# A change to a kernel

A Trainium2 kernel in Tile. Each change is traced through the code before it is run; then its result is given, and at the end why.

## The inputs

From the reference program:

~~~python
D_MODEL = 1024
BATCH = 1
SEQ = 512
DEPTH = 2
GRID_W = 64
CTX_LEN = 256
N_MIXERS = 2
HEAD_DIM = 64
NORM_EPS = 1e-6
ATTN_SCALE = HEAD_DIM ** -0.5
A_HEADS = 16
A_KV_HEADS = 4
A_GROUP = A_HEADS // A_KV_HEADS
A_WIDTH = A_HEADS * HEAD_DIM
A_KV_WIDTH = A_KV_HEADS * HEAD_DIM
A_IN = 2 * A_WIDTH + 2 * A_KV_WIDTH
ROPE_THETA = 10000.0
ROPE_AXIS_DIM = HEAD_DIM // 2
ROPE_HALF = ROPE_AXIS_DIM // 2
Q_BLOCK = 128
B_HEADS = 16
B_WIDTH = B_HEADS * HEAD_DIM
B_IN = 4 * B_WIDTH
WIN_R = 8
WIN_C = 16
N_A_LAYERS = (DEPTH + N_MIXERS - 1) // N_MIXERS
N_B_LAYERS = DEPTH // N_MIXERS
DEPTH_2 = 1
M_HEADS = 4
M_HEAD_DIM = 256
M_WIDTH = M_HEADS * M_HEAD_DIM
M_CHUNK = 64
CONV_WIDTH = 4
N_HEADS = 8
N_KV_GROUPS = 2
N_HPG = N_HEADS // N_KV_GROUPS
N_HEAD_DIM = 64
N_WIDTH = N_HEADS * N_HEAD_DIM
N_KV_WIDTH = N_KV_GROUPS * N_HEAD_DIM
CMP_BLOCK = 32
CMP_STRIDE = 16
CMP_HIDDEN = 128
SEL_BLOCK = 64
SEL_TOPK = 16
WINDOW = 512
ROPE_THETA_2 = 500000.0
ROPE_DIM = N_HEAD_DIM // 4
def setup_inputs(seed=0):
    out = dict(first_inputs(seed))
    for name, value in second_inputs(seed + 1).items():
        if name != "x":
            out[name + "_2"] = value
    return out
def setup_inputs(seed=0):
    import zlib
    import numpy as np
    out = dict(_drawn_inputs(seed))
    spreads = {}
    factors = {'ctx': 2.834,
     'norm_g': 8.0,
     'b_mod': 8.0,
     'a_q_norm_g': 8.0,
     'a_k_norm_g': 8.0,
     'b_rpb': 8.0,
     'final_norm_g': 2.75,
     'norm_g_2': 3.229,
     'conv_q_b_2': 64.0,
     'conv_k_b_2': 64.0,
     'b_igate_2': 200.0,
     'mh_norm_g_2': 6.322,
     'cmp_pos_k_2': 8.0,
     'cmp_w1_k_2': 3.198,
     'cmp_w2_k_2': 3.309,
     'cmp_pos_v_2': 7.344,
     'b_nsa_gate_2': 8.0}
    for name, (base, spread) in spreads.items():
        noise = np.random.default_rng([zlib.crc32(name.encode()), seed]).standard_normal(out[name].shape)
        drawn = base * np.exp(spread * noise) if base else spread * noise
        out[name] = __import__('jax').numpy.asarray(drawn.astype(out[name].dtype))
    for name, factor in factors.items():
        out[name] = (out[name] * factor).astype(out[name].dtype)
    return out
~~~

## The kernel

This version passes the check below. Parts that the changes do not touch are left out, as marked.

~~~python
import math
from contextlib import ExitStack
import numpy as np
import concourse.bass as bass
import concourse.tile as tile
from concourse import mybir
from concourse._compat import with_exitstack
F32 = mybir.dt.float32
F32R = mybir.dt.float32r
I32 = mybir.dt.int32
AF = mybir.ActivationFunctionType
ALU = mybir.AluOpType
AX = mybir.AxisListType
PSUM = bass.MemoryType.PSUM
T, LC, D = 512, 256, 1024
NT = T + LC
KC = D // 128
EPS = 1e-6
NEG = -1e30
SEGS = ((0, T, 0), (T, NT, 1))
VEC = {}
# ... lines 22 to 41 left out
        lo, hi = CST[name]
# ... lines 43 to 49 left out
    half = np.arange(8, dtype=np.float32)
# ... lines 51 to 59 left out
    for qt in range(4):
# ... lines 61 to 63 left out
    row, col = (tok % 8).astype(np.float32), (tok // 8).astype(np.float32)
# ... lines 65 to 69 left out
    qc, ms = p // 8, []
    for i, k0, n in ((0, 0, 24), (1, 8, 32), (3, 40, 24)):
# ... lines 72 to 78 left out
P_OFF = {}
_n = 0
for _name, _w in (("m_q", 1024), ("m_k", 1024), ("m_v", 1024), ("m_o", 1024), ("m_z", 1024), ("m_i", 4), ("m_f", 4),
                  ("n_q", 512), ("n_kc", 128), ("n_vc", 128), ("n_ks", 128), ("n_vs", 128), ("n_kw", 128),
# ... lines 83 to 94 stand in the diff
    def run(self):
        self.setup()
# ... lines 97 to 110 stand in the diff
    def v(self, name, i=0, n=1):
        lo, _ = VEC[name]
        return self.vec[:, lo + i:lo + i + n]
    def c(self, name):
        lo, hi = CST[name]
        p0 = CPART[name]
        return self.csts[p0][:, lo - p0:hi - p0]
# ... lines 118 to 123 left out
    def setup(self):
# ... lines 125 to 128 left out
        self.x0 = []
# ... lines 130 to 140 left out
        th = self.const.tile([128, KC, 2], F32, name="cth")
        nc.scalar.activation(th, self.cT, AF.Tanh, scale=0.5)
        nc.vector.scalar_tensor_tensor(cs[:, :, 0:2], th, 1.0, self.cT, op0=ALU.add, op1=ALU.mult)
# ... lines 144 to 154 stand in the diff
            for r in range(2):
                for q in range(4):
                    k = 4 * r + q
                    nc.tensor.matmul(p[32 * q:32 * q + 32, :256], self.cs[:, k, :], w[:, k, :], start=r == 0,
                                     stop=r == 1, tile_position=(0, 32 * q))
            ev = self.wp.tile([128, 256], F32, name="modev", tag="modev", bufs=1)
            nc.scalar.copy(ev, p[:, :256])
            pm = self.pt()
            for i in range(2):
                nc.tensor.matmul(pm[:, 2 * i:2 * i + 2], ev[:, i * 128:(i + 1) * 128], self.c("sel"), start=True,
                                 stop=True)
            nc.vector.tensor_tensor(self.mod[l][:, 2 * j:2 * j + 2, :],
                                    pm[:, 0:4].rearrange("p (a b) -> p a b", a=2),
                                    self.vec[:, lo + 2 * j:lo + 2 * j + 2].unsqueeze(2).to_broadcast([128, 2, 2]),
                                    op=ALU.add)
            if j == 7:
                nlo, nhi = VEC[f"ng{l}"]
# ... lines 172 to 177 stand in the diff
        return self.mod[l][:, 16 + k, w:w + 1]
    def rsqrt(self, pool, ms, n, name):
        nc = self.nc
        p = ms.shape[0]
        v = pool.tile([128, n], F32, name=name + "v", tag="rsv", bufs=2)[:p]
        nc.vector.tensor_scalar(v, ms, EPS, None, op0=ALU.add)
        y = pool.tile([128, n], F32, name=name, tag=name, bufs=2)[:p]
        yi = y.bitcast(I32)
        nc.vector.tensor_scalar(yi, v.bitcast(I32), 1, None, op0=ALU.logical_shift_right)
        nc.vector.tensor_scalar(yi, yi, -1, 0x5F3759DF, op0=ALU.mult, op1=ALU.add)
# ... lines 188 to 221 stand in the diff
        for k in range(KC):
# ... lines 223 to 229 stand in the diff
                if lo >= n:
                    continue
                nc.scalar.activation(hh[:, lo:hi], t[:, lo:hi], AF.Identity, bias=self.sh(l, k, w),
                                     scale=self.G[l][:, k, w:w + 1])
                nc.gpsimd.tensor_scalar(t[:, lo:hi], t[:, lo:hi], self.G[l][:, k, w:w + 1], self.sh(l, k, w),
                                        op0=ALU.mult, op1=ALU.add)
# ... lines 236 to 251 stand in the diff
    def mm3(self, out, w, hs, lo, hi):
# ... lines 253 to 260 left out
    def mm3t(self, out, w, hs, tok, n0=0, n=None):
        wh, wl = w
        mm = self.nc.tensor.matmul
        nk = len(hs)
        sl = slice(n0, None if n is None else n0 + n)
        for k in range(nk):
            xh, xl = hs[k]
            mm(out, tok(xh), wh[:, k, sl], start=k == 0, stop=False)
            mm(out, tok(xh), wl[:, k, sl], start=False, stop=False)
            mm(out, tok(xl), wh[:, k, sl], start=False, stop=k == nk - 1)
    def silu2(self, pool, dst, ps, n):
        th = pool.tile([128, n], F32, name="th", tag="tmp", bufs=4)
        self.nc.scalar.activation(th, ps, AF.Tanh, scale=0.5)
        self.nc.vector.scalar_tensor_tensor(dst, th, 1.0, ps, op0=ALU.add, op1=ALU.mult)
# ... lines 275 to 287 left out
            self.nc.gpsimd.dma_start(dst[s * 64:(s + 1) * 64], hl[h * 64:(h + 1) * 64, s, :n])
# ... lines 289 to 300 stand in the diff
        nc.vector.reciprocal(rc, sm)
        dg = pool.tile([128, 128], F32, name="dg", tag="dg", bufs=3)
        nc.vector.tensor_scalar(dg, self.ident, rc, gain, op0=ALU.mult, op1=ALU.mult)
        return dg
# ... lines 305 to 322 left out
    def keys_a(self, la, hs, w, KD):
        nc = self.nc
        kg = la.tile([128, NT], F32, name="kg", tag="tmp", bufs=4)
        sq = la.tile([128, NT], F32, name="sq", tag="tmp", bufs=4)
        for lo, hi, _ in SEGS:
            p = self.pj()
            self.mm3(p[:, :hi - lo], w, hs, lo, hi)
            nc.scalar.activation(kg[:, lo:hi], p[:, :hi - lo], AF.Copy, scale=self.v("kg"))
            nc.scalar.activation(sq[:, lo:hi], p[:, :hi - lo], AF.Square)
# ... lines 332 to 345 stand in the diff
        nc.vector.tensor_tensor(hl[:, 1], kg, hl[:, 0].bitcast(F32), op=ALU.subtract)
        for h in range(2):
            kd = la.tile([128, 2, NT], F32R, name="KD", tag="KD", bufs=3)
            self.dup(kd, hl, h)
            KD.append(kd)
    def layer_a(self):
        nc, tc = self.nc, self.tc
# ... lines 353 to 370 stand in the diff
            V = la.tile([128, 6, 256], F32, name="Va")
            self.keys_a(la, hs, self.half(wk, 0), KD)
            w = self.wload("a_w_in", 1280, 256)
            for i in range(6):
# ... lines 375 to 390 stand in the diff
                    p = self.pj()
                    self.mm3(p[:, :hi - lo], w, hs, lo, hi)
                    nc.scalar.activation(qg[:, lo:hi], p[:, :hi - lo], AF.Copy, scale=self.v("qg"))
# ... lines 394 to 397 left out
                rs = la.tile([128, 2, 12], F32, name="rs", tag="rs", bufs=2)
# ... lines 399 to 401 left out
                hl = la.tile([128, 2, NT], F32R, name="hl", tag="hl", bufs=1)
                nc.scalar.copy(hl[:, 0], qg)
                nc.vector.tensor_tensor(hl[:, 1], qg, hl[:, 0].bitcast(F32), op=ALU.subtract)
# ... lines 405 to 433 stand in the diff
                    for b in range(nb):
                        for h in range(2):
                            nc.tensor.matmul(o[h * 64:(h + 1) * 64, :128], V[:, k0 // 128 + b, kv * 64:(kv + 1) * 64],
# ... lines 437 to 443 stand in the diff
            for c in range(8):
                if c % 2 == 0:
                    raw = self.wload("a_w_out", c * 128, 256)
# ... lines 447 to 450 left out
                for lo, hi, s in SEGS:
                    p = self.pj()
                    self.mm3(p[:, :hi - lo], w, os_, lo, hi)
                    nc.vector.scalar_tensor_tensor(x1[s], p[:, :hi - lo], self.gate(0, c, s), xr[:, lo:hi],
                                                   op0=ALU.mult, op1=ALU.add)
                nc.sync.dma_start(self.xsave[c], x1[0])
# ... lines 457 to 465 stand in the diff
        for k, t in enumerate(chunks):
            hh = self.hp.tile([128, n], F32R, name=f"Hh{k}", tag=f"Hh{k}", bufs=1)
            hl = self.hp.tile([128, n], F32R, name=f"Hl{k}", tag=f"Hl{k}", bufs=1)
# ... lines 469 to 474 left out
    def layer_b(self):
        nc, tc = self.nc, self.tc
        VTOK = (None, 64, 192, 320, 512, 640)
        KEYS = ((0, 192), (64, 256), (192, 256), (320, 192))
        BLK = (((0, 64, 0, 0), (64, 128, 0, 1), (192, 128, 0, 4), (320, 128, 0, 5)),
# ... lines 480 to 489 stand in the diff
                for u in range(2):
                    for q in range(2):
                        nc.gpsimd.tensor_copy(e[:, u, q * 64:(q + 1) * 64], hs[k][u][:, q * 448:q * 448 + 64])
                edge.append((e[:, 0], e[:, 1]))
            OZ = []
            BM = [lb.tile([128, 640], F32, name=f"BM{i}") for i in range(2)]
# ... lines 496 to 516 stand in the diff
                    self.mm3(p[:, :hi - lo], w, hs, lo, hi)
                    nc.scalar.copy(hl[:, 0, lo:hi], p[:, :hi - lo])
                    nc.vector.tensor_tensor(hl[:, 1, lo:hi], p[:, :hi - lo], hl[:, 0, lo:hi].bitcast(F32),
                                            op=ALU.subtract)
# ... lines 521 to 527 stand in the diff
                nc.scalar.activation(hl[:, 0], p, AF.Copy, scale=0.125)
                nc.vector.scalar_tensor_tensor(hl[:, 1], p, 0.125, hl[:, 0].bitcast(F32), op0=ALU.mult,
                                               op1=ALU.subtract)
# ... lines 531 to 541 stand in the diff
                                      bass.AP(tensor=self.a["rpb"].tensor,
                                              offset=self.a["rpb"].offset + 2 * j * 8 * 376 + (15 - u) * 8,
                                              ap=[[376, 8], [8 * 376, 2], [1, 256]]))
                for h in range(2):
                    for c0, n, r0 in ((0, 192, 64), (192, 256, 0), (448, 192, 0)):
                        nc.gpsimd.tensor_tensor(BM[h][:, c0:c0 + n], rb[:, h, r0:r0 + n], mnb[:, c0:c0 + n],
                                                op=ALU.add)
                for qt in range(4):
                    k0, nl = KEYS[qt]
# ... lines 551 to 557 stand in the diff
                                nc.tensor.matmul(s[:, lo:hi], q, KD[:, h, u, c0:c0 + hi - lo], start=u == 0,
                                                 stop=u == 1)
                        P = lb.tile([128, 512], F32, name="Pb", tag="Pb", bufs=3)[:, :nk]
                        mx = lb.tile([128, 6], F32, name="mxb", tag="mxb", bufs=4)
# ... lines 562 to 573 left out
                    for b, (_, n, s0, vt) in enumerate(BLK[qt]):
                        for h in range(2):
                            hc = (2 * (j % 2) + h) * 64
                            nc.tensor.matmul(o[h * 64:(h + 1) * 64, :128], V[s0:s0 + n, vt, hc:hc + 64],
# ... lines 578 to 584 stand in the diff
            for c in range(8):
                if c % 2 == 0:
                    raw = self.wload("b_w_out", c * 128, 256)
# ... lines 588 to 593 left out
                nc.vector.scalar_tensor_tensor(x2.rearrange("p (r c) -> p c r", r=8),
                                               p.rearrange("p (c r) -> p c r", r=8), self.gate(1, c, 0),
                                               xr.rearrange("p (c r) -> p c r", r=8), op0=ALU.mult,
                                               op1=ALU.add)
# ... lines 598 to 606 stand in the diff
            nc.vector.tensor_tensor(t, t, ms[:, 4:8], op=ALU.mult)
# ... lines 608 to 615 stand in the diff
            nc.vector.scalar_tensor_tensor(x, x, self.v("fg", k), R[:, :T], op0=ALU.mult, op1=ALU.mult)
            t = hp.tile([128, T], F32, name="ht", tag="tmp", bufs=4)
# ... lines 618 to 621 left out
            nc.vector.scalar_tensor_tensor(hl, t, self.v("ng2", k), hh.bitcast(F32), op0=ALU.mult, op1=ALU.subtract)
            hs.append((hh, hl))
# ... lines 624 to 633 stand in the diff
            self.gates(lm, zp, hs)
            ya = self.mlstm(lm, zp, hs)
        with tc.tile_pool(name="ln", bufs=1) as ln:
            yb = self.nsa(ln, zp, hs)
        with tc.tile_pool(name="lf", bufs=1) as lf:
            self.merge(lf, zp, hs, ya, yb)
    def gates(self, lm, zp, hs):
        nc = self.nc
        w2 = self.a["w_in_2"].rearrange("(k p) n -> p k n", p=128)
        raw = self.wp.tile([128, KC, 256], F32, name="raw", tag="raw", bufs=self.wbufs[0])[:, :, :96]
        hi = self.wp.tile([128, KC, 256], F32R, name="whi", tag="whi", bufs=self.wbufs[1])[:, :, :96]
        lo = self.wp.tile([128, KC, 256], F32R, name="wlo", tag="wlo", bufs=self.wbufs[1])[:, :, :96]
# ... lines 646 to 653 stand in the diff
        nc.sync.dma_start(gb, self.a["gb"])
# ... lines 655 to 663 left out
        pm = self.pt()
# ... lines 665 to 671 left out
        nc.scalar.activation(t, t, AF.Exp, scale=-1.0)
        nc.scalar.activation(t, t, AF.Ln, bias=1.0)
# ... lines 674 to 681 left out
        pm = self.pt()
# ... lines 683 to 696 left out
        nc.scalar.activation(u, p, AF.Identity, bias=self.v(cb, c), scale=self.v(cw, 24 + c))
# ... lines 698 to 702 left out
        nc.scalar.activation(th, u, AF.Tanh, scale=0.5)
        nc.vector.scalar_tensor_tensor(dst, th, 1.0, u, op0=ALU.add, op1=ALU.mult)
    def mlstm(self, lm, zp, hs):
# ... lines 706 to 708 left out
        ya = []
        for hd in range(4):
# ... lines 711 to 726 left out
            for c in range(2):
# ... lines 728 to 732 left out
                p = self.pj()
                self.mm3(p, self.half(wz, c), hs, 0, T)
# ... lines 735 to 741 stand in the diff
            gm = lm.tile([128, T], F32, name="gm", tag="gm", bufs=2)
            nc.scalar.activation(ng, pg[:, :T], AF.Copy, scale=-1.0)
            nc.gpsimd.tensor_tensor(gm.rearrange("p (a b) -> p a b", a=4), ng.rearrange("p (a b) -> p a b", a=4),
                                    self.c("causT").unsqueeze(1).to_broadcast([128, 4, 128]), op=ALU.add)
# ... lines 746 to 752 stand in the diff
                nc.scalar.activation(dd[:, t0:t0 + 128], gm[:, t0:t0 + 128], AF.Exp, bias=self.ccol[:, j, hd:hd + 1])
# ... lines 754 to 780 left out
            nb = lm.tile([128, 4], F32, name="nb", tag="nb", bufs=2)
# ... lines 782 to 787 left out
                    nc.tensor.transpose(pts[c][:, i * 128:(i + 1) * 128], num[:, i, c * 128:(c + 1) * 128], self.ident)
# ... lines 789 to 794 stand in the diff
        nc = self.nc
        pi = pool.tile([128, T], I32, name="posi", tag="tmp", bufs=4)
# ... lines 797 to 833 left out
            w = self.wp.tile([128, 16, 128], F32, name="raw", tag="raw", bufs=self.wbufs[0])
# ... lines 835 to 849 left out
        pm = self.pt()
# ... lines 851 to 854 left out
    def nsa(self, ln, zp, hs):
# ... lines 856 to 864 left out
        kcT = vc = None
        for u, wname in ((0, "cmp_w1_k"), (1, "cmp_w1_v")):
# ... lines 867 to 871 left out
            pm = self.pt()
            if u == 0:
                for h in range(2):
# ... lines 875 to 886 stand in the diff
            p = self.pj()
# ... lines 888 to 898 left out
        w2 = self.a["w_in_2"].rearrange("(k p) n -> p k n", p=128)
        raw = self.wp.tile([128, KC, 256], F32, name="raw", tag="raw", bufs=self.wbufs[0])
        hi = self.wp.tile([128, KC, 256], F32R, name="whi", tag="whi", bufs=self.wbufs[1])
# ... lines 902 to 909 stand in the diff
            self.mm3t(p[:, :256], (hi, lo), hs, lambda x: x[:, i * 128:(i + 1) * 128])
            nc.scalar.copy(V[:, i, :], p[:, :256])
        gc = ln.tile([128, 24], F32, name="gc0")
        nc.vector.tensor_scalar(gc, self.gn[:, 0, :], self.c("rowv"), None, op0=ALU.mult)
        yb = []
        for j in range(4):
# ... lines 916 to 923 left out
            t = ln.tile([128, T], F32, name="qt", tag="tmp", bufs=4)
# ... lines 925 to 929 left out
            Q = ln.tile([128, 2, T], F32R, name="Q", tag="Q", bufs=2)
# ... lines 931 to 936 left out
            for qt in range(4):
                qs = slice(qt * 128, (qt + 1) * 128)
                nk = (qt + 1) * 128
# ... lines 940 to 946 stand in the diff
                    P, dg = self.nsa_probs(ln, s[:, :31], mcmp[:, qt, :], 31, gate)
                    units.append((h, vc[:31, g * 64:(g + 1) * 64], self.turn(ln, P, dg, [(0, 31, 0)])[:31, 0, :]))
# ... lines 949 to 955 stand in the diff
                        P, dg = self.nsa_probs(ln, s[:, :nk], caus[:, 512 - nk:], nk,
                                               self.gn[:, qt, hd * 3 + 1 + br:hd * 3 + 2 + br])
# ... lines 958 to 961 left out
                for h in range(2):
                    us = [u for u in units if u[0] == h]
# ... lines 964 to 969 stand in the diff
        nc = self.nc
        P = ln.tile([128, 512], F32, name="P", tag="P", bufs=3)[:, :n]
        mx = ln.tile([128, 4], F32, name="mx", tag="mx", bufs=4)
# ... lines 973 to 975 left out
        nc.scalar.activation(P, P, AF.Exp, bias=mx[:, 1:2], scale=0.125, accum_out=mx[:, 2:3])
        nc.vector.reciprocal(mx[:, 3:4], mx[:, 2:3])
        dg = ln.tile([128, 128], F32, name="dg", tag="dg", bufs=3)
        nc.vector.tensor_scalar(dg, self.ident, mx[:, 3:4], gate, op0=ALU.mult, op1=ALU.mult)
        return P, dg
    def merge(self, lf, zp, hs, ya, yb):
# ... lines 982 to 1003 left out
        for c in range(8):
# ... lines 1005 to 1014 left out
            nc.gpsimd.tensor_tensor(ta, ta, tb, op=ALU.add)
            hh = lf.tile([128, T], F32R, name="mgh", tag=f"mgh{c}")
# ... lines 1017 to 1022 stand in the diff
# ... lines 1023 to 1036 left out
        s1 = lf.tile([128, 4], F32, name="s1")
        nc.vector.tensor_reduce(s1, ss, axis=AX.X, op=ALU.add)
# ... lines 1039 to 1045 left out
    def mm3t_add(self, out, w, hs, tok):
        wh, wl = w
        mm = self.nc.tensor.matmul
        nk = len(hs)
        for k in range(nk):
            xh, xl = hs[k]
# ... lines 1052 to 1060 stand in the diff
    I = {k: np.asarray(v) for k, v in inp.items()}
# ... lines 1062 to 1109 left out
~~~

## The check

Each version is built for the chip and then run in the instruction-level simulator with its race detector on. The run must end, and the outputs must be finite and agree with the reference within bounds. A version can fail by a data race, a semaphore race, a deadlock, NaN or inf, wrong values, a read of memory that it has not written, or a refusal by the build. The simulator fills memory that was never written with NaN and refuses most reads of bytes that still belong to an earlier tile. Tile gives a tile its slot at its first write; tiles of one tag take their slots in the order in which the code first writes them, while other ready work may be reordered; a deadlock over slots is found when the kernel is built. The race detector takes semaphore waits and drains, with what follows from them, as order. Queue order serves between TensorE's matmuls and transposes, except in the row-tile case below; on another engine it does not order a compute instruction's write after an earlier compute instruction's read, whatever the distance. It also counts as data races, when nothing orders them, two engines on one PSUM bank and 32-partition quadrant, reads included; two matmuls from different row tiles of one tiling mode into one bank and quadrant; and two Pool instructions in which different Q7 cores both read or both write the same 16 partitions, the cores being counted from each operand's start partition. A wait on an engine's compute instruction covers its earlier compute instructions. Most reads of SBUF or PSUM bytes last written under another tensor's name are refused, padding included.

## Change 1, to the kernel above

~~~diff
--- before.py
+++ after.py
@@ -83,12 +83,13 @@
                   ("n_vw", 128), ("n_g", 24), ("n_z", 512), ("g_a", 1024), ("g_b", 1024)):
     P_OFF[_name] = _n
     _n += _w
+MODS = [(0, i) for i in range(8, 12)] + [(1, i) for i in range(12)]
+PB = [(2, 3, 2, 1), (2, 3, 2, 1), (2, 3, 2, 1)]
 class Net:
-    def __init__(self, ctx, tc, a, out):
-        self.ctx, self.tc, self.nc, self.a, self.out = ctx, tc, tc.nc, a, out
+    def __init__(self, ctx, tc, a, out, dbg=None):
+        self.ctx, self.tc, self.nc, self.a, self.out, self.dbg = ctx, tc, tc.nc, a, out, dbg
         self.const = ctx.enter_context(tc.tile_pool(name="const", bufs=1))
         self.xp = ctx.enter_context(tc.tile_pool(name="xp", bufs=1))
-        self.ps = ctx.enter_context(tc.tile_pool(name="ps", bufs=1, space=PSUM))
         self.wide = True
         dram = ctx.enter_context(tc.tile_pool(name="dr", bufs=1, space=bass.MemoryType.DRAM))
         self.xsave = dram.tile([KC, 128, T], F32, name="xsave")
@@ -97,14 +98,19 @@
         self.layer_a()
         self.layer_b()
         self.second()
+    def probe(self, name, ap):
+        if self.dbg and name in self.dbg:
+            if ap.dtype == F32R:
+                ap = ap.bitcast(F32)
+            self.nc.sync.dma_start(self.dbg[name], ap)
     def pj(self):
-        return self.ps.tile([128, 512], F32, name="pj", tag="pj", bufs=2)
+        return self.ps.tile([128, 512], F32, name="pj", tag="pj", bufs=self.pb[0])
     def pt(self):
-        return self.ps.tile([128, 512], F32, name="pt", tag="pt", bufs=1)
-    def s2(self):
-        return self.ps.tile([128, 1024], F32, name="s2", tag="s2", bufs=2)
+        return self.ps.tile([128, 512], F32, name="pt", tag="pt", bufs=self.pb[2])
+    def s1(self):
+        return self.ps.tile([128, 512], F32, name="s1", tag="s1", bufs=self.pb[1])
     def po(self):
-        return self.ps.tile([128, 512], F32, name="po", tag="po", bufs=1)
+        return self.ps.tile([128, 512], F32, name="po", tag="po", bufs=self.pb[3])
     def xpair(self, k):
         return (self.xp.tile([128, T], F32, name=f"C{k}", tag=f"C{k}"),
                 self.xp.tile([128, LC], F32, name=f"D{k}", tag=f"D{k}"))
@@ -144,11 +150,11 @@
         self.cs = cs
         self.mod = [self.const.tile([128, 24, 2], F32, name=f"mod{l}") for l in range(2)]
         self.G = [self.const.tile([128, 8, 2], F32, name=f"G{l}") for l in range(2)]
-    def modulation(self, l):
+    def modulation(self, l, js):
         nc = self.nc
         wm = self.a["w_mod"][l].rearrange("(k p) n -> p k n", p=128)
         lo = VEC[f"bm{l}"][0]
-        for j in range(12):
+        for j in js:
             w = self.wp.tile([128, KC, 256], F32, name="raw", tag="raw", bufs=self.wbufs[0])
             nc.sync.dma_start(w, wm[:, :, j * 256:(j + 1) * 256])
             p = self.pj()
@@ -172,6 +178,7 @@
                 nc.vector.scalar_tensor_tensor(self.G[l], self.mod[l][:, 8:16, :], 1.0,
                                                self.vec[:, nlo:nhi].unsqueeze(2).to_broadcast([128, 8, 2]),
                                                op0=ALU.add, op1=ALU.mult)
+        self.probe(f"mod{l}", self.mod[l])
     def sh(self, l, k, w):
         return self.mod[l][:, k, w:w + 1]
     def gate(self, l, k, w):
@@ -188,34 +195,35 @@
         t = pool.tile([128, n], F32, name=name + "t", tag="rst", bufs=2)[:p]
         for _ in range(3):
             nc.vector.tensor_tensor(t, y, v, op=ALU.mult)
-            nc.vector.tensor_tensor(t, t, y, op=ALU.mult)
-            nc.vector.tensor_scalar(t, t, -0.5, 1.5, op0=ALU.mult, op1=ALU.add)
-            nc.vector.tensor_tensor(y, y, t, op=ALU.mult)
+            nc.vector.scalar_tensor_tensor(t, t, -0.5, y, op0=ALU.mult, op1=ALU.mult)
+            nc.vector.scalar_tensor_tensor(y, t, 1.5, y, op0=ALU.add, op1=ALU.mult)
         return y
     def stat_begin(self):
-        return self.s2()
-    def stat_add(self, st, sq, k, n):
+        return self.s1(), self.s1()
+    def stat_add(self, st, sq, k):
         q, r = k % 4, k // 4
-        for lo in range(0, n, 512):
-            hi = min(n, lo + 512)
-            self.nc.tensor.matmul(st[32 * q:32 * q + 32, lo:hi], self.ones32, sq[:, lo:hi], start=r == 0, stop=r == 1,
-                                  tile_position=(0, 32 * q))
-    def stat_ms(self, pool, st, n):
-        nc = self.nc
-        ev = pool.tile([128, n], F32, name="stev", tag="tmp", bufs=4)
-        for lo in range(0, n, 512):
-            hi = min(n, lo + 512)
-            nc.scalar.copy(ev[:, lo:hi], st[:, lo:hi])
+        self.nc.tensor.matmul(st[32 * q:32 * q + 32, :sq.shape[1]], self.ones32, sq, start=r == 0, stop=r == 1,
+                              tile_position=(0, 32 * q))
+    def stat_ms(self, pool, sts, ns):
+        nc = self.nc
         pm = self.pt()
-        for i in range(n // 128):
-            nc.tensor.matmul(pm[:, i:i + 1], ev[:, i * 128:(i + 1) * 128], self.c("ones"), start=True, stop=True)
-        return pm[:, :n // 128]
-    def bcast(self, cols, n):
-        R = self.s2()
-        for i in range(n // 128):
+        c = 0
+        for st, n in zip(sts, ns):
+            ev = pool.tile([128, NT], F32, name="stev", tag="tmp", bufs=4)[:, :n]
+            nc.scalar.copy(ev, st[:, :n])
+            for i in range(n // 128):
+                nc.tensor.matmul(pm[:, c:c + 1], ev[:, i * 128:(i + 1) * 128], self.c("ones"), start=True, stop=True)
+                c += 1
+        return pm[:, :c]
+    def bcast(self, cols):
+        R = self.s1()
+        n = cols.shape[1]
+        for i in range(n):
             self.nc.tensor.matmul(R[:, i * 128:(i + 1) * 128], cols[:, i:i + 1].to_broadcast([128, 128]), self.ident,
                                   start=True, stop=True)
-        return R
+        return R[:, :n * 128]
+    def bcast2(self, r):
+        return self.bcast(r[:, 0:4]), self.bcast(r[:, 4:6])
     def hsplit(self, hp, xs, R, l, n):
         nc = self.nc
         hs = []
@@ -223,7 +231,7 @@
             t = hp.tile([128, n], F32, name="ht", tag="tmp", bufs=4)
             for lo, hi, w in SEGS:
                 if lo < n:
-                    nc.vector.tensor_tensor(t[:, lo:hi], xs[k][w], R[:, lo:hi], op=ALU.mult)
+                    nc.vector.tensor_tensor(t[:, lo:hi], xs[k][w], R[w], op=ALU.mult)
             hh = self.hp.tile([128, n], F32R, name=f"Hh{k}", tag=f"Hh{k}", bufs=1)
             hl = self.hp.tile([128, n], F32R, name=f"Hl{k}", tag=f"Hl{k}", bufs=1)
             for lo, hi, w in SEGS:
@@ -236,16 +244,26 @@
             nc.vector.tensor_tensor(hl, t, hh.bitcast(F32), op=ALU.subtract)
             hs.append((hh, hl))
         return hs
-    def wload(self, name, col, n, nk=KC):
-        nc = self.nc
+    def wload(self, name, cols, n, nk=KC):
+        nc = self.nc
+        if isinstance(cols, int):
+            cols = (cols,)
         w2 = self.a[name].rearrange("(k p) n -> p k n", p=128)
-        raw = self.wp.tile([128, KC, 256], F32, name="raw", tag="raw", bufs=self.wbufs[0])[:, :nk, :n]
-        nc.sync.dma_start(raw, w2[:, :, col:col + n])
-        hi = self.wp.tile([128, KC, 256], F32R, name="whi", tag="whi", bufs=self.wbufs[1])[:, :nk, :n]
-        lo = self.wp.tile([128, KC, 256], F32R, name="wlo", tag="wlo", bufs=self.wbufs[1])[:, :nk, :n]
-        nc.scalar.copy(hi, raw)
-        nc.vector.tensor_tensor(lo, raw, hi.bitcast(F32), op=ALU.subtract)
+        m = n * len(cols)
+        raw = self.wp.tile([128, KC, 256], F32, name="raw", tag="raw", bufs=self.wbufs[0])[:, :nk, :m]
+        for i, c in enumerate(cols):
+            nc.sync.dma_start(raw[:, :, i * n:(i + 1) * n], w2[:, :, c:c + n])
+        hi = self.wp.tile([128, KC, 256], F32R, name="whi", tag="whi", bufs=self.wbufs[1])[:, :nk, :m]
+        lo = self.wp.tile([128, KC, 256], F32R, name="wlo", tag="wlo", bufs=self.wbufs[1])[:, :nk, :m]
+        self.wsplit(raw, hi, lo)
         return hi, lo
+    def wsplit(self, raw, hi, lo):
+        nc = self.nc
+        nk = raw.shape[1]
+        for k in range(0, nk, nk // 2):
+            s = slice(k, k + nk // 2)
+            nc.scalar.copy(hi[:, s], raw[:, s])
+            nc.vector.tensor_tensor(lo[:, s], raw[:, s], hi[:, s].bitcast(F32), op=ALU.subtract)
     @staticmethod
     def half(w, i):
         return tuple(x[:, :, i * 128:(i + 1) * 128] for x in w)
@@ -289,12 +307,6 @@
     def dup(self, dst, hl, h):
         for s in range(2):
             self.nc.gpsimd.dma_start(dst[s * 64:(s + 1) * 64], hl[h * 64:(h + 1) * 64])
-    def probs(self, pool, src, n, scale, nb, gain):
-        nc = self.nc
-        P = pool.tile([128, 768], F32, name="P", tag="P", bufs=3)[:, :n]
-        sm = pool.tile([128, 1], F32, name="sm", tag="sm", bufs=4)
-        nc.scalar.activation(P, src, AF.Exp, bias=nb, scale=scale, accum_out=sm)
-        return P, self.diag(pool, sm, gain)
     def diag(self, pool, sm, gain):
         nc = self.nc
         rc = pool.tile([128, 1], F32, name="rc", tag="rc", bufs=4)
@@ -332,14 +344,14 @@
         pm = self.pt()
         self.head_stat(pm, 0, sq, NT)
         r = self.rsqrt(la, pm[:, :12], 12, "rk")
-        R = self.s2()
+        R = self.s1(), self.s1()
         for i in range(6):
             for h in range(2):
-                nc.tensor.matmul(R[h * 64:(h + 1) * 64, i * 128:(i + 1) * 128],
+                nc.tensor.matmul(R[i // 4][h * 64:(h + 1) * 64, i % 4 * 128:(i % 4 + 1) * 128],
                                  r[:, 2 * i + h:2 * i + h + 1].to_broadcast([128, 64]), self.ident,
                                  start=True, stop=True)
-        for lo, hi, _ in SEGS:
-            nc.vector.tensor_tensor(kg[:, lo:hi], kg[:, lo:hi], R[:, lo:hi], op=ALU.mult)
+        for lo, hi, w in SEGS:
+            nc.vector.tensor_tensor(kg[:, lo:hi], kg[:, lo:hi], R[w][:, :hi - lo], op=ALU.mult)
         self.rope(la, kg[:, :T], self.c("cos"), self.c("sin"), _QUAD_SWAP16, T)
         hl = la.tile([128, 2, NT], F32R, name="hl", tag="hl", bufs=1)
         nc.scalar.copy(hl[:, 0], kg)
@@ -353,18 +365,21 @@
         ones32 = self.const.tile([128, 32], F32, name="ones32")
         nc.vector.memset(ones32, 1.0)
         self.ones32 = ones32
-        with tc.tile_pool(name="wa", bufs=1) as wp, tc.tile_pool(name="la", bufs=1) as la, \
+        with tc.tile_pool(name="psa", bufs=1, space=PSUM) as self.ps, tc.tile_pool(name="wa", bufs=1) as wp, tc.tile_pool(name="la", bufs=1) as la, \
                 tc.tile_pool(name="ha", bufs=1) as hp:
-            self.hp, self.wp, self.wbufs = hp, wp, (2, 2)
-            self.modulation(0)
+            self.hp, self.wp, self.wbufs, self.pb = hp, wp, (2, 2), PB[0]
+            self.modulation(0, range(8))
             st = self.stat_begin()
             for k in range(KC):
                 sq = la.tile([128, NT], F32, name="sq", tag="tmp", bufs=4)
                 for lo, hi, w in SEGS:
                     nc.scalar.activation(sq[:, lo:hi], self.x0[k][w], AF.Square)
-                self.stat_add(st, sq, k, NT)
-            r = self.rsqrt(la, self.stat_ms(la, st, NT), 6, "rx")
-            hs = self.hsplit(la, self.x0, self.bcast(r, NT), 0, NT)
+                    self.stat_add(st[w], sq[:, lo:hi], k)
+            r = self.rsqrt(la, self.stat_ms(la, st, (T, LC)), 6, "rx")
+            hs = self.hsplit(la, self.x0, self.bcast2(r), 0, NT)
+            for k in range(KC):
+                self.probe(f"h0h{k}", hs[k][0])
+                self.probe(f"h0l{k}", hs[k][1])
             self.cload(la, "cos")
             wk = self.wload("a_w_in", 1024, 256)
             KD = []
@@ -375,16 +390,13 @@
                 p = self.pj()
                 self.mm3t(p[:, :256], w, hs, lambda x: x[:, i * 128:(i + 1) * 128])
                 nc.scalar.copy(V[:, i, :], p[:, :256])
+            self.probe("Va", V)
             OZ = []
-            for j in range(8):
-                if j == 2:
-                    self.keys_a(la, hs, self.half(self.wload("a_w_in", 1024, 256), 1), KD)
-                if j == 4:
-                    self.modulation(1)
+            wq, wz, QS, ZS = {}, {}, {}, {}
+            def qproj(j):
                 if j % 2 == 0:
-                    rq = self.wload("a_w_in", j * 128, 256)
-                    rz = self.wload("a_w_in", 1536 + j * 128, 256)
-                w = self.half(rq, j % 2)
+                    wq[j] = self.wload("a_w_in", j * 128, 256)
+                w = self.half(wq[j - j % 2], j % 2)
                 qg = la.tile([128, NT], F32, name="qg", tag="tmp", bufs=4)
                 sq = la.tile([128, NT], F32, name="sq", tag="tmp", bufs=4)
                 for lo, hi, _ in SEGS:
@@ -405,29 +417,50 @@
                 Q = la.tile([128, 2, NT], F32R, name="Q", tag="Q", bufs=2)
                 for h in range(2):
                     self.stack(Q[:, h], hl, h, NT)
-                w = self.half(rz, j % 2)
+                QS[j] = (Q, rs)
+            def zproj(j):
+                if j % 2 == 0:
+                    wz[j] = self.wload("a_w_in", 1536 + j * 128, 256)
+                w = self.half(wz[j - j % 2], j % 2)
                 z = self.xpair(j)
                 for lo, hi, u in SEGS:
                     p = self.pj()
                     self.mm3(p[:, :hi - lo], w, hs, lo, hi)
                     self.silu2(la, z[u], p[:, :hi - lo], hi - lo)
+                ZS[j] = z
+            def att(j):
+                Q, rs = QS[j]
+                z = ZS[j]
                 kv = j // 2
                 for qt in range(6):
                     nk = NT if qt < 4 else LC
                     k0 = 0 if qt < 4 else T
                     PTs = []
+                    sc = self.s1()
                     for h in range(2):
-                        s = self.s2()
-                        for u in range(2):
-                            for lo in range(0, nk, 512):
-                                hi = min(nk, lo + 512)
-                                nc.tensor.matmul(s[:, lo:hi], Q[:, h, qt * 128:(qt + 1) * 128],
-                                                 KD[kv][:, u, k0 + lo:k0 + hi], start=u == 0, stop=u == 1)
-                        mx = la.tile([128, 2], F32, name="mx", tag="mx", bufs=4)
-                        nc.vector.tensor_reduce(mx[:, 0:1], s[:, :nk], axis=AX.X, op=ALU.max)
+                        P = la.tile([128, NT], F32, name="P", tag="P", bufs=3)
+                        mx = la.tile([128, 6], F32, name="mx", tag="mx", bufs=4)
+                        parts = []
+                        if qt < 4:
+                            parts.append((self.s1(), 0, T))
+                        parts.append((sc[:, h * LC:(h + 1) * LC], T, NT))
+                        for i, (s, lo, hi) in enumerate(parts):
+                            for u in range(2):
+                                nc.tensor.matmul(s, Q[:, h, qt * 128:(qt + 1) * 128], KD[kv][:, u, lo:hi],
+                                                 start=u == 0, stop=u == 1)
+                            nc.vector.tensor_reduce(mx[:, i:i + 1], s, axis=AX.X, op=ALU.max)
                         i = 2 * qt + h
-                        nc.vector.tensor_tensor(mx[:, 1:2], mx[:, 0:1], rs[:, 1, i:i + 1], op=ALU.mult)
-                        P, dg = self.probs(la, s[:, :nk], nk, rs[:, 0, i:i + 1], mx[:, 1:2], 0.5)
+                        if qt < 4:
+                            nc.vector.tensor_scalar(mx[:, 2:3], mx[:, 0:1], mx[:, 1:2], rs[:, 1, i:i + 1],
+                                                    op0=ALU.max, op1=ALU.mult)
+                        else:
+                            nc.vector.tensor_tensor(mx[:, 2:3], mx[:, 0:1], rs[:, 1, i:i + 1], op=ALU.mult)
+                        for u, (s, lo, hi) in enumerate(parts):
+                            nc.scalar.activation(P[:, lo - k0:hi - k0], s, AF.Exp, bias=mx[:, 2:3],
+                                                 scale=rs[:, 0, i:i + 1], accum_out=mx[:, 3 + u:4 + u])
+                        if qt < 4:
+                            nc.vector.tensor_tensor(mx[:, 3:4], mx[:, 3:4], mx[:, 4:5], op=ALU.add)
+                        dg = self.diag(la, mx[:, 3:4], 0.5)
                         PTs.append(self.turn(la, P, dg, [(b * 128, 128, 0) for b in range(nk // 128)]))
                     o = self.po()
                     nb = nk // 128
@@ -437,7 +470,21 @@
                                              PTs[h][:, b, :], start=b == 0, stop=b == nb - 1)
                     zz = z[qt // 4][:, qt % 4 * 128:(qt % 4 + 1) * 128]
                     nc.vector.tensor_tensor(zz, o[:, :128], zz, op=ALU.mult)
-                OZ.append(z)
+            def extra(j):
+                for l, i in MODS[2 * j:2 * j + 2]:
+                    self.modulation(l, (i,))
+            qproj(0)
+            zproj(0)
+            for j in range(8):
+                if j == 1:
+                    self.keys_a(la, hs, self.half(self.wload("a_w_in", 1024, 256), 1), KD)
+                if j < 7:
+                    qproj(j + 1)
+                att(j)
+                if j < 7:
+                    zproj(j + 1)
+                extra(j)
+            OZ = [ZS[j] for j in range(8)]
             os_ = self.osplit(OZ, NT)
             st = self.stat_begin()
             self.x1 = []
@@ -457,9 +504,9 @@
                 sq = la.tile([128, NT], F32, name="sq", tag="tmp", bufs=4)
                 for lo, hi, w in SEGS:
                     nc.scalar.activation(sq[:, lo:hi], x1[w], AF.Square)
-                self.stat_add(st, sq, c, NT)
+                    self.stat_add(st[w], sq[:, lo:hi], c)
                 self.x1.append(x1)
-            self.r1 = self.rsqrt(self.const, self.stat_ms(la, st, NT), 6, "r1")
+            self.r1 = self.rsqrt(self.const, self.stat_ms(la, st, (T, LC)), 6, "r1")
     def osplit(self, chunks, n):
         nc = self.nc
         res = []
@@ -480,10 +527,12 @@
                ((0, 128, 0, 1), (128, 128, 0, 2), (256, 128, 0, 4), (384, 128, 0, 5)),
                ((0, 128, 0, 2), (128, 128, 0, 3), (256, 128, 0, 4), (384, 128, 0, 5)),
                ((0, 128, 0, 3), (128, 64, 64, 0), (192, 128, 0, 4), (320, 128, 0, 5)))
-        with tc.tile_pool(name="wb", bufs=1) as wp, tc.tile_pool(name="lb", bufs=1) as lb, \
+        with tc.tile_pool(name="psb", bufs=1, space=PSUM) as self.ps, tc.tile_pool(name="wb", bufs=1) as wp, tc.tile_pool(name="lb", bufs=1) as lb, \
                 tc.tile_pool(name="hb", bufs=1) as hp:
-            self.hp, self.wp, self.wbufs, self.wide = hp, wp, (1, 3), False
-            hs = self.hsplit(lb, self.x1, self.bcast(self.r1, NT), 1, NT)
+            self.hp, self.wp, self.wbufs, self.wide, self.pb = hp, wp, (1, 3), False, PB[1]
+            hs = self.hsplit(lb, self.x1, self.bcast2(self.r1), 1, NT)
+            for k in range(KC):
+                self.probe(f"h1h{k}", hs[k][0])
             edge = []
             for k in range(KC):
                 e = self.xp.tile([128, 2, 128], F32R, name=f"D{k}", tag=f"D{k}")
@@ -496,21 +545,21 @@
             BMC = ((0, 192), (192, 256), (192, 256), (448, 192))
             self.cload(lb, "mnb")
             mnb = self.c("mnb")
-            for j in range(8):
-                if j % 2 == 0:
-                    rv = self.wload("b_w_in", 2048 + j * 128, 256)
-                    V = lb.tile([128, 6, 256], F32, name="Vb", tag="Vb", bufs=1)
-                    for i in range(6):
-                        p = self.pj()
-                        if i == 0:
-                            self.mm3t(p[:, :256], rv, edge, lambda x: x)
-                        else:
-                            self.mm3t(p[:, :256], rv, hs, lambda x: x[:, VTOK[i]:VTOK[i] + 128])
-                        nc.scalar.copy(V[:, i, :], p[:, :256])
-                    rk = self.wload("b_w_in", 1024 + j * 128, 256)
-                    rq = self.wload("b_w_in", j * 128, 256)
-                    rz = self.wload("b_w_in", 3072 + j * 128, 256)
-                w = self.half(rk, j % 2)
+            wz, VS, QS, ZS = {}, {}, {}, {}
+            def vproj(j):
+                rv = self.wload("b_w_in", 2048 + j * 128, 256)
+                V = lb.tile([128, 6, 256], F32, name="Vb", tag="Vb", bufs=1)
+                for i in range(6):
+                    p = self.pj()
+                    if i == 0:
+                        self.mm3t(p[:, :256], rv, edge, lambda x: x)
+                    else:
+                        self.mm3t(p[:, :256], rv, hs, lambda x: x[:, VTOK[i]:VTOK[i] + 128])
+                    nc.scalar.copy(V[:, i, :], p[:, :256])
+                VS[j // 2] = V
+            def kqproj(j):
+                wkq = self.wload("b_w_in", (1024 + j * 128, j * 128), 128)
+                w = self.half(wkq, 0)
                 hl = lb.tile([128, 2, NT], F32R, name="hl", tag="hl", bufs=1)
                 for lo, hi, _ in SEGS:
                     p = self.pj()
@@ -521,7 +570,7 @@
                 KD = lb.tile([128, 2, 2, NT], F32R, name="KD", tag="KD", bufs=1)
                 for h in range(2):
                     self.dup(KD[:, h], hl, h)
-                w = self.half(rq, j % 2)
+                w = self.half(wkq, 1)
                 hl = lb.tile([128, 2, NT], F32R, name="hl", tag="hl", bufs=1)[:, :, :T]
                 p = self.pj()
                 self.mm3(p, w, hs, 0, T)
@@ -531,11 +580,19 @@
                 Q = lb.tile([128, 2, T], F32R, name="Q", tag="Q", bufs=2)
                 for h in range(2):
                     self.stack(Q[:, h], hl, h, T)
-                w = self.half(rz, j % 2)
+                QS[j] = (Q, KD)
+            def zproj(j):
+                if j % 2 == 0:
+                    wz[j] = self.wload("b_w_in", 3072 + j * 128, 256)
+                w = self.half(wz[j - j % 2], j % 2)
                 z = self.xp.tile([128, T], F32, name=f"C{j}", tag=f"C{j}")
                 p = self.pj()
                 self.mm3(p, w, hs, 0, T)
                 self.silu2(lb, z, p, T)
+                ZS[j] = z
+            def att(j):
+                Q, KD = QS[j]
+                z, V = ZS[j], VS[j // 2]
                 rb = lb.tile([128, 2, 256], F32, name="rb", tag="rb", bufs=2)
                 for u in range(16):
                     nc.sync.dma_start(rb[u * 8:(u + 1) * 8],
@@ -551,7 +608,7 @@
                     nk = nl + LC
                     PTs = []
                     for h in range(2):
-                        s = self.s2()
+                        s = self.s1()
                         q = Q[:, h, qt * 128:(qt + 1) * 128]
                         for lo, hi, c0 in ((0, nl, k0), (nl, nk, T)):
                             for u in range(2):
@@ -578,7 +635,18 @@
                                              PTs[h][s0:s0 + n, b, :], start=b == 0, stop=b == 3)
                     zz = z[:, qt * 128:(qt + 1) * 128]
                     nc.vector.tensor_tensor(zz, o[:, :128], zz, op=ALU.mult)
-                OZ.append((z,))
+            vproj(0)
+            kqproj(0)
+            zproj(0)
+            for j in range(8):
+                if j < 7:
+                    if j % 2 == 1:
+                        vproj(j + 1)
+                    kqproj(j + 1)
+                att(j)
+                if j < 7:
+                    zproj(j + 1)
+            OZ = [(ZS[j],) for j in range(8)]
             os_ = self.osplit(OZ, T)
             st = self.stat_begin()
             self.x2 = []
@@ -598,9 +666,9 @@
                 for u, g in ((0, 1.0), (1, self.v("fg", c))):
                     sq = lb.tile([128, NT], F32, name="sq", tag="tmp", bufs=4)[:, :T]
                     nc.scalar.activation(sq, x2, AF.Square, scale=g)
-                    self.stat_add(st[:, u * T:(u + 1) * T], sq, c, T)
+                    self.stat_add(st[u], sq, c)
                 self.x2.append(x2)
-            ms = self.stat_ms(lb, st, 2 * T)
+            ms = self.stat_ms(lb, st, (T, T))
             r = self.rsqrt(self.const, ms[:, 0:4], 4, "r2")
             t = self.const.tile([128, 4], F32, name="ms2")
             nc.vector.tensor_tensor(t, r, r, op=ALU.mult)
@@ -608,8 +676,8 @@
             self.r2 = (r, self.rsqrt(self.const, t, 4, "r2b"))
     def hsplit2(self, hp):
         nc = self.nc
-        R = self.bcast(self.r2[0], T)
-        R2 = self.bcast(self.r2[1], T)
+        R = self.bcast(self.r2[0])
+        R2 = self.bcast(self.r2[1])
         hs = []
         for k in range(KC):
             x = self.x2[k]
@@ -624,10 +692,11 @@
         return hs
     def second(self):
         nc, tc = self.nc, self.tc
+        self.ps = self.ctx.enter_context(tc.tile_pool(name="psc", bufs=1, space=PSUM))
         zp = self.ctx.enter_context(tc.tile_pool(name="zp", bufs=1))
         self.wp = self.ctx.enter_context(tc.tile_pool(name="wc", bufs=1))
         self.hp = self.ctx.enter_context(tc.tile_pool(name="hc", bufs=1))
-        self.wbufs, self.wide = (2, 2), False
+        self.wbufs, self.wide, self.pb = (2, 2), False, PB[2]
         with tc.tile_pool(name="lm", bufs=1) as lm:
             hs = self.hsplit2(lm)
             self.hs2 = hs
@@ -646,8 +715,7 @@
         nc.gpsimd.memset(raw, 0.0)
         for c, name, n in ((0, "m_i", 4), (32, "m_f", 4), (64, "n_g", 24)):
             nc.sync.dma_start(raw[:, :, c:c + n], w2[:, :, P_OFF[name]:P_OFF[name] + n])
-        nc.scalar.copy(hi, raw)
-        nc.vector.tensor_tensor(lo, raw, hi.bitcast(F32), op=ALU.subtract)
+        self.wsplit(raw, hi, lo)
         p = self.pj()
         self.mm3(p[:96, :], (hi, lo), hs, 0, T)
         gb = self.const.tile([128, 2], F32, name="gb")
@@ -735,7 +803,7 @@
                 self.silu2(lm, z, p, T)
                 nc.vector.scalar_tensor_tensor(z, to, 1.0, z, op0=ALU.add, op1=ALU.mult)
                 Z.append(z)
-            pg = self.s2()
+            pg = self.s1()
             nc.tensor.matmul(pg[:, :T], self.ident[0:4, hd:hd + 1].to_broadcast([4, 128]), self.g4, start=True,
                              stop=True)
             ng = lm.tile([128, T], F32, name="ng", tag="ng", bufs=2)
@@ -746,7 +814,7 @@
             PT = lm.tile([128, 4, T], F32, name="mPT", tag="mPT", bufs=1)
             for j in range(4):
                 t0 = 128 * j
-                s = self.s2()
+                s = self.s1()
                 for c in range(2):
                     nc.tensor.matmul(s[:, t0:T], k[:, c, t0:t0 + 128], q[:, c, t0:T], start=c == 0, stop=c == 1)
                 dd = lm.tile([128, T], F32, name="dd", tag="dd", bufs=2)
@@ -789,6 +857,7 @@
             for c in range(2):
                 nc.vector.scalar_tensor_tensor(Z[c], pts[c], mg[:, 2 * hd + c:2 * hd + c + 1], Z[c], op0=ALU.mult,
                                                op1=ALU.mult)
+                self.probe(f"ya{2 * hd + c}", Z[c])
                 ya.append((Z[c],))
         return ya
     def rope_tables(self, pool):
@@ -875,12 +944,14 @@
                     nc.tensor.matmul(pm[h * 64:(h + 1) * 64, :64], cw[:, 0, :], hT, start=True, stop=True)
                 kcT = ln.tile([128, 64], F32, name="kcT")
                 nc.vector.tensor_copy(kcT, pm[:, :64])
+                self.probe("kcT", kcT)
             else:
                 for g in range(2):
                     nc.tensor.matmul(pm[:32, g * 64:(g + 1) * 64], hT[:, g * 32:(g + 1) * 32], cw[:, 1, :],
                                      start=True, stop=True)
                 vc = ln.tile([32, 128], F32, name="vc")
                 nc.vector.tensor_copy(vc, pm[:32, :128])
+                self.probe("vc", vc)
         KD = []
         for name in ("n_ks", "n_kw"):
             w = self.wload("w_in_2", P_OFF[name], 128)
@@ -902,8 +973,7 @@
         lo = self.wp.tile([128, KC, 256], F32R, name="wlo", tag="wlo", bufs=self.wbufs[1])
         for i, name in enumerate(("n_vs", "n_vw")):
             nc.sync.dma_start(raw[:, :, i * 128:(i + 1) * 128], w2[:, :, P_OFF[name]:P_OFF[name] + 128])
-        nc.scalar.copy(hi, raw)
-        nc.vector.tensor_tensor(lo, raw, hi.bitcast(F32), op=ALU.subtract)
+        self.wsplit(raw, hi, lo)
         V = ln.tile([128, 4, 256], F32, name="Vn")
         for i in range(4):
             p = self.pj()
@@ -940,7 +1010,7 @@
                 units = []
                 for h in range(2):
                     hd = 2 * j + h
-                    s = self.s2()
+                    s = self.s1()
                     nc.tensor.matmul(s[:, :31], qr[h * 64:(h + 1) * 64, qs],
                                      kcT[h * 64:(h + 1) * 64, g * 32:g * 32 + 31], start=True, stop=True)
                     gate = gc[:, hd * 3:hd * 3 + 1] if qt == 0 else self.gn[:, qt, hd * 3:hd * 3 + 1]
@@ -949,7 +1019,7 @@
                 for br in range(2):
                     for h in range(2):
                         hd = 2 * j + h
-                        s = self.s2()
+                        s = self.s1()
                         for u in range(2):
                             nc.tensor.matmul(s[:, :nk], Q[:, h, qs], KD[2 * br + g][:, u, :nk], start=u == 0,
                                              stop=u == 1)
@@ -964,6 +1034,7 @@
                     for i, (_, vv, pp) in enumerate(us):
                         nc.tensor.matmul(o[h * 64:(h + 1) * 64, :128], vv, pp, start=i == 0, stop=i == len(us) - 1)
                 nc.vector.tensor_tensor(z[:, qs], o[:, :128], z[:, qs], op=ALU.mult)
+            self.probe(f"yb{j}", z)
             yb.append((z,))
         return yb
     def nsa_probs(self, ln, s, mask, n, gate):
@@ -1017,6 +1088,7 @@
             nc.scalar.activation(hh, ta, AF.Copy, scale=0.5)
             hl = lf.tile([128, T], F32R, name="mgl", tag=f"tg_b{c}")
             nc.vector.scalar_tensor_tensor(hl, ta, 0.5, hh.bitcast(F32), op0=ALU.mult, op1=ALU.subtract)
+            self.probe(f"mgh{c}", hh)
             mg.append((hh, hl))
         fgb = lf.tile([128, D], F32, name="fgb")
         nc.sync.dma_start(fgb, bass.AP(tensor=self.a["fg2"].tensor, offset=self.a["fg2"].offset,
@@ -1052,9 +1124,10 @@
             mm(out, tok(xh), wh[:, k, :], start=False, stop=False, skip_group_check=True)
             mm(out, tok(xh), wl[:, k, :], start=False, stop=False, skip_group_check=True)
             mm(out, tok(xl), wh[:, k, :], start=False, stop=k == nk - 1, skip_group_check=True)
-def _build(tc, a, out):
+def _build(tc, a, out, dbg=None):
     with ExitStack() as ctx:
-        Net(ctx, tc, a, out).run()
+        net = Net(ctx, tc, a, out, dbg)
+        net.run()
 def _cols(v):
     return np.ascontiguousarray(np.asarray(v).reshape(-1, 128).T)
 def _layout(inp):
~~~

### Trace

1. The diff in order, without judgement.
   - `MODS`, `PB`: constants. `PB` gives `pj` 2, `s1` 3, `pt` 2 and `po` 1. The `ps` pool moves into each layer.
   - `probe`: a DMA only when `dbg` is set.
   - `modulation(l, js)`: a subset of columns.
   - `rsqrt`: four vector operations become three.
   - `stat_*`, `bcast`, `hsplit`: the two-bank `s2` becomes pairs of one-bank `s1`.
   - `wload`/`wsplit`: several column blocks, split in K halves.
   - `probs` removed; `keys_a` R in two banks.
   - Layer A: `qproj`, `zproj`, `att`, `extra` pipelined; `keys_a` at `j == 1`.
   - Layer B: `vproj`, `kqproj`, `zproj`, `att` pipelined.
   - `second`: `psc` pool, `s1` for `s2`, `wsplit`, probes.

2. PSUM space. Each tile is `[128, 512]` F32, 2048 bytes, one bank. 2+3+2+1 = 8, and the Trainium skill's PSUM page gives 8 banks per partition. `psa` and `psb` close with their layers, and `psc` opens in `second()` after both. `self.r1` and `self.r2` live in `const`, computed before their PSUM pool closes. It fits exactly.

3. Statistics. `st[0]` gets 512 columns and `st[1]` 256 in layer A. For k=0..3, `start` is true on four different quadrants; k=4..7 accumulate with r=1. Reads are `st[:, :n]`, so the unwritten half of `st[1]` is not touched. `stat_ms` makes c=6 columns in A and 8 in B, matching `ms[:, 4:8]`. `bcast2` takes columns 0:4 and 4:6, widths 512 and 256, and `R[w]` in `hsplit` has the same width as its segment. At most two `s1` tiles are held here out of three.

4. `rsqrt`. Old: y·(1.5 − 0.5·y²v). New: t = y·v, t = (t·−0.5)·y, y = (t+1.5)·y. The values are the same, and the in-place operands coincide exactly.

5. `modulation`. `range(8)` writes mod columns 0..15, and at j=7 `G` reads 8:16, all written; `sh` uses 0..7. `gate(0)` needs 16..23, from (0,8)..(0,11) in `MODS`. 4+12 = 16 pairs, two per j for j=0..7, so `MODS[14:16]` is the last and everything is written before the `a_w_out` loop and layer B.

6. `wload`. For nk=8, slices 0:4 and 4:8 cover it all. `kqproj` loads K columns at 1024+128j into 0:128 and Q at 128j into 128:256; `half(wkq, 0)` and `half(wkq, 1)` agree. In `gates` the memset precedes the three DMAs under one tile name, so every byte read by `wsplit` is written.

7. Layer A attention, qt=0. The `s1` tiles are the h=0 part, `sc`, and the h=1 part: three live, three slots. h=0 writes `sc` 0:256, h=1 writes 256:512. Does the second `start` destroy the first half? It clears bits, not data, per the Trainium skill's PSUM page, and the h=0 group has already ended with `stop=u == 1`. Vector and Scalar reads of `sc` against the h=1 matmuls share a bank in one tile, which Tile serialises. `mx` columns 0,1 are maxima, 2 the bias, 3,4 the sums; each is written before it is read. For qt=4 only `sc` is used: columns 0, 2 and 3, and `P[:, 0:256]`; `turn` gets two blocks.

8. Layer A weights, two slots. `wq[0]` and `wz[0]` are live in j=0; `zproj(1)` ends `wz[0]` before j=1. At j=1 `keys_a` loads one, `qproj(2)` one, then `zproj(2)` follows after `keys_a` is done. At j=2 `qproj(3)` and `zproj(3)` finish them. Never more than two with uses ahead.

9. Layer A `KD`, bufs=3. `keys_a` at j=1 makes KD[2] and KD[3] while `att(1)` (kv=0) still has to read KD[0], and KD[1] serves j=2,3. KD[3] is the fourth tile. Can this lock? KD[3]'s `dup` waits for `att(1)`. Behind it `hl` (bufs=1) holds back `qproj(2)`. `att(1)` needs Q(1), `rs` of j=1, z(1) and KD[0], all produced in j=0 or earlier. The held `qg` takes one of four `tmp` slots; its `pj` tiles are already copied out. Nothing that `att(1)` visibly reads comes from KD[3], so it can be scheduled ahead and KD[0] is released. KD[2] and KD[3] are first used in `att(4)`. `Q` and `rs` have two slots, for j and j+1.

10. Layer B, `KD` bufs=1 and `Vb` bufs=1. `kqproj(1)` needs the KD slot that `att(0)` still reads: its K `hl` is held, and its Q projection leaves one `pj` tile waiting. `att(0)` needs Q(0), KD(0), V(0) and z(0), all already made, so it goes on with `s1` and `po`. At j=1 `vproj(2)` cannot write `V` until `att(1)` is finished; two `pj` banks then wait on the copies. `att(1)` visibly takes `s1` and `po`. `turn` is in lines left out, so its PSUM tag is not printed; were it `pj`, this would lock, while `pt` leaves it free.

11. Layer B weights, three slots: `wz[0]`, then one `wkq`, then `rv`. At j=1 `wz[0]` is already finished by `zproj(1)`. `raw` has one slot, freed by `wsplit`, whose `whi`/`wlo` slots do not wait on attention here. `att(j)` takes `VS[j // 2]`, and `vproj(2)` sets `VS[1]` for j=2,3.

12. Other places. In `mlstm`, `pg` and `s` use 512 columns of one bank; the NSA scores have nk ≤ 512; `hsplit2` holds two `s1`. SBUF growth is a few columns of `mx`, and `stev` shrinks in B from 4096 to 3072 bytes. `dbg` is None, so `probe` does nothing.

13. Weighing. No wrong index, unwritten read or bank conflict was found. The riskiest new accesses are KD[3] made before `att(1)`, and `KD`/`Vb` refilled in B before the attention that still reads them. They are closed in layer A by `Q, rs = QS[j]`, `z = ZS[j]` and `KD[kv]`, and in layer B by `Q, KD = QS[j]` and `z, V = ZS[j], VS[j // 2]`, whose operands were all produced earlier, so attention can be scheduled first. The remaining doubt is a slot deadlock through `turn`. The forecast is a pass.

Verdict before the run: it passes the check (chance of passing: 72 in 100).

### Result

The version passed the check.

## Why change 1 passed

A near version deadlocked:

~~~text
DeadlockException: Deadlock detected!
Tile Hh0_5266 (needed by I-5268, InstTensorCopy from kernel.py::514) is waiting for a slot of tag 'Hh0' (without tag= or offset=, a tile's tag is its name) of pool 'ha' (bufs=1); all of that tag's slots are held by Hh0_341.
Tile whi_1983 (needed by I-1985, InstTensorCopy from kernel.py::261) is waiting for a slot of tag 'whi' (without tag= or offset=, a tile's tag is its name) of pool 'wa' (bufs=2); all of that tag's slots are held by whi_1419, whi_1883.
[cut]
~~~

From that version to this one (the hunks that bear on the fault; 4 others are left out):

~~~diff
--- before.py
+++ after.py
@@ -473,5 +477,5 @@
             zproj(0)
             for j in range(8):
-                if j == 2:
+                if j == 1:
                     self.keys_a(la, hs, self.half(self.wload("a_w_in", 1024, 256), 1), KD)
                 if j < 7:
~~~

The tightest place is the weight slots of layer A: `whi` and `wlo` have two each (`self.wbufs` is `(2, 2)`). `if j == 1:` puts the `keys_a` load before `qproj(2)` and after `zproj(1)`, so `wq[0]` and `wz[0]` have had their last use. The order is then the `keys_a` weight, `wq[2]`, `wz[2]`. `zproj(2)` comes after `keys_a` in the code, so at most two have uses ahead.

In the near version, `if j == 2:` placed that load after `qproj(2)` and `zproj(2)`. `qproj(3)` and `zproj(3)` still needed `wq[2]` and `wz[2]`, yet stand after `keys_a`. Their `pj` and `tmp` tiles are first written after those of `keys_a`, which wait for its weight. That closes the circle. The message shows `whi_1983` waiting on `whi_1419` and `whi_1883`, likely the `keys_a` weight against `wq[2]` and `wz[2]`. The `Hh0_5266` line is likely a consequence: `osplit` waits for the `hs` tile that the stalled projections still read.

The rule that tiles of one tag are first written in code order comes from the check's text; that a later tile waits while earlier ones hold all the slots is what the message shows. Layer B is not needed to explain this: the printed lines of the message name only the pools `ha` and `wa`, both of layer A.

On a chip. No chip run of this version is shown, and a pass in the simulator leaves that open.

The trace in hindsight. The forecast was right. Step 8 decided it: its count, "Never more than two with uses ahead", is the one that the near version breaks with three.

Step 11 is false in "do not wait on attention here". The weight of `kqproj(3)` needs the slot of `vproj(2)`'s `rv` or of the next `wkq`. Both wait behind `V` copies, which wait for `att(1)`. This is harmless, since `att(1)` needs neither.

Step 13 names `KD[3]` and `KD`/`Vb` as riskiest and passes over the `whi` order that step 8 had closed.

Steps 9 and 10 rested partly on the left-out `turn`; the build settles that doubt, as no slot deadlock arose. Step 9 is also wrong that `KD[3]` is first used in `att(4)`: with `kv = j // 2` only `KD[2]` is, and `KD[3]` is first used in `att(6)`; its conclusion does not change.

To carry over. When a load from a shared weight tag is moved in a pipelined loop, count at its new place the earlier tiles of that tag whose last use comes later in code order; they must number fewer than `bufs` where those last uses wait behind the work of the moved load, as they did here through `pj` and `tmp`.
